# A change to a kernel

A Trainium2 kernel in raw Bass. Each change is traced through the code before it is run; then its result is given, and at the end why.

## The inputs

From the reference program:

~~~python
D_MODEL = 1024
BATCH = 1
SEQ = 2048
DEPTH = 1
CHUNK = 64
CONV_WIDTH = 3
D_CONV = D_MODEL
HEAD_DIM = 64
N_HEADS = D_MODEL // HEAD_DIM
D_RWKV = N_HEADS * HEAD_DIM
DECAY_RANK = 64
AAA_RANK = 64
VMIX_RANK = 32
GATE_RANK = 128
N_EXPERTS = 32
N_GROUPS = 8
EXPERTS_PER_GROUP = N_EXPERTS // N_GROUPS
TOP_K = 2
D_EXPERT = 512
M_BLK = 128
NORM_EPS = 1e-6
LN_X_EPS = 64e-5
N_PLAIN = 3 * D_CONV + 2 * D_MODEL
N_SHIFT = 3 * D_RWKV + DECAY_RANK + AAA_RANK + GATE_RANK
N_IN = N_PLAIN + N_SHIFT
kernel_name = 'hybrid_conv_rwkv7_grouped_moe_trunk'
_drawn_inputs = setup_inputs
def setup_inputs(seed: int = 0) -> dict:
    key = jax.random.key(seed)
    ks = jax.random.split(key, 32)
    f32 = jnp.float32
    nrm = lambda k, shape, scale: jax.random.normal(k, shape, f32) * scale
    inv = lambda n: float(n) ** -0.5
    return {
        'x': nrm(ks[0], (BATCH, SEQ, D_MODEL), 1.0),
        'c': nrm(ks[1], (BATCH, D_MODEL), 1.0),
        'w_ada': nrm(ks[2], (DEPTH, D_MODEL, 6 * D_MODEL), 0.5 * inv(D_MODEL)),
        'b_ada': nrm(ks[3], (DEPTH, 6 * D_MODEL), 0.01),
        'norm1_gain': 1.0 + nrm(ks[4], (DEPTH, D_MODEL), 0.05),
        'norm2_gain': 1.0 + nrm(ks[5], (DEPTH, D_MODEL), 0.05),
        'w_in': nrm(ks[6], (DEPTH, D_MODEL, N_IN), inv(D_MODEL)),
        'token_mu': jax.random.uniform(ks[7], (DEPTH, N_SHIFT), f32),
        'conv_w': nrm(ks[8], (DEPTH, CONV_WIDTH, D_CONV), inv(CONV_WIDTH)),
        'w0': jnp.linspace(-6.0, -1.0, D_RWKV, dtype=f32)[None, :] + nrm(ks[9], (DEPTH, D_RWKV), 0.1),
        'decay_up': nrm(ks[10], (DEPTH, DECAY_RANK, D_RWKV), 0.1 * inv(DECAY_RANK)),
        'a0': nrm(ks[11], (DEPTH, D_RWKV), 0.1),
        'aaa_up': nrm(ks[12], (DEPTH, AAA_RANK, D_RWKV), 0.5 * inv(AAA_RANK)),
        'gate_up': nrm(ks[13], (DEPTH, GATE_RANK, D_RWKV), inv(GATE_RANK)),
        'k_k': 0.85 + nrm(ks[14], (DEPTH, D_RWKV), 0.05),
        'k_a': 1.0 + nrm(ks[15], (DEPTH, D_RWKV), 0.05),
        'r_k': nrm(ks[16], (DEPTH, N_HEADS, HEAD_DIM), 0.1),
        'ln_x_w': 1.0 + nrm(ks[17], (DEPTH, D_RWKV), 0.05),
        'ln_x_b': nrm(ks[18], (DEPTH, D_RWKV), 0.01),
        'vmix_down': nrm(ks[19], (DEPTH - 1, D_MODEL, VMIX_RANK), inv(D_MODEL)),
        'vmix_up': nrm(ks[20], (DEPTH - 1, VMIX_RANK, D_RWKV), inv(VMIX_RANK)),
        'v0': nrm(ks[21], (DEPTH - 1, D_RWKV), 0.1),
        'w_out': nrm(ks[22], (DEPTH, D_MODEL, D_MODEL), inv(D_MODEL)),
        'w_router': nrm(ks[23], (D_MODEL, N_EXPERTS), inv(D_MODEL)),
        'router_bias': nrm(ks[24], (N_EXPERTS,), 0.01),
        'w_expert_in': nrm(ks[25], (DEPTH, N_EXPERTS, D_MODEL, 2 * D_EXPERT), inv(D_MODEL)),
        'w_expert_out': nrm(ks[26], (DEPTH, N_EXPERTS, D_EXPERT, D_MODEL), inv(D_EXPERT)),
        'final_gain': 1.0 + nrm(ks[27], (D_MODEL,), 0.05),
    }
def setup_inputs(seed=0):
    import zlib
    import numpy as np
    out = dict(_drawn_inputs(seed))
    spreads = {}
    factors = {'decay_up': 8.0,
     'a0': 4.535,
     'k_k': 4.097,
     'k_a': 3.375,
     'ln_x_w': 3.959,
     'ln_x_b': 34.188}
    for name, (base, spread) in spreads.items():
        noise = np.random.default_rng([zlib.crc32(name.encode()), seed]).standard_normal(out[name].shape)
        drawn = base * np.exp(spread * noise) if base else spread * noise
        out[name] = __import__('jax').numpy.asarray(drawn.astype(out[name].dtype))
    for name, factor in factors.items():
        out[name] = (out[name] * factor).astype(out[name].dtype)
    return out
~~~

## The kernel

This version passes the check below. Parts that the changes do not touch are left out, as marked.

~~~python
import math
from contextlib import ExitStack
import concourse.bass as bass
from concourse import mybir
F32 = mybir.dt.float32
I32 = mybir.dt.int32
U32 = mybir.dt.uint32
ALU = mybir.AluOpType
ACT = mybir.ActivationFunctionType
AX = mybir.AxisListType
ds = bass.ds
P = 128
D = 1024
KT = D // P
T = 2048
G = 512
NG = T // G
# ... lines 18 to 20 left out
NTILE = T // P
HD = 64
# ... lines 23 to 27 left out
NF = 4
# ... lines 29 to 33 left out
N_PLAIN = 5 * D
RANK_COL = N_PLAIN + 3 * D
# ... lines 36 to 54 left out
PLAN = [(name, lv, b, 0) for what, name, *more in SCHED if what == "use" and 1 in more[1]
        for lv in more[:1] for b in range(2)]
NUSE = len(PLAN)
assert [x[1:] for x in SCHED if x[0] == "hop"] == [(k, c) for c in range(NC) for k in ("x", "u", "sy")]
def pair_of(u):
    return 1 if u[0] in ("LT", "Z", "T") or u[:2] == ("TR", 5) else 0
ON_ACT = [u for u in PLAN if u[0] == "TR"]
ON_DVE = [u for u in PLAN if u[0] != "TR"]
# ... lines 63 to 79 stand in the diff
        for n in "y8_in o_out".split():
            SL[n] = [ctx.enter_context(nc.semaphore(f"{n}{s}")) for s in range(NF)]
        x_rows_in = SL["x_in"] + SL["x5_in"]
        X_USES = NTILE // 2
        w_in_sem = [ctx.enter_context(nc.semaphore(f"w_{n}_in")) for n, _ in COLS]
        def sb(stack, name, shape, dt=F32):
            return stack.enter_context(nc.sbuf_tensor(name, shape, dt))
        def dram(name, shape, dt=F32):
            return nc.dram_tensor(name, shape, dt, kind="Internal").ap()
        rank_s = dram("rank_s", [2, P, T])
        merged_s = dram("merged_s", [D, T])
        x1_s = dram("x1_s", [T, D])
        xn2_s = dram("xn2_s", [T, D])
        ada_s = dram("ada_s", [48, P])
        y_s = dram("y_s", [NBLK * P, D])
        banks = [ctx.enter_context(nc.psum_tensor(f"bank{i}", [P, 512], F32)) for i in range(8)]
        PJ = banks[0:2]
# ... lines 97 to 102 stand in the diff
        tri = sb(ctx, "tri", [P, P])
        mN = sb(ctx, "mN", [P, 2 * HD])
        m0s = sb(ctx, "m0s", [P, HD])
        m0Ts = sb(ctx, "m0Ts", [P, HD])
        mlevs = sb(ctx, "mlevs", [P, 5, HD])
        idents = sb(ctx, "idents", [P, HD])
        PT = sb(ctx, "PT", [P, NQ, KT])
        PT2 = sb(ctx, "PT2", [P, 18])
        om2 = sb(ctx, "om2", [P, 2])
        adaT = sb(ctx, "adaT", [P, 48])
# ... lines 113 to 158 stand in the diff
        LTb = [sb(p4, f"LTb{x}", [P, NC, 2 * HD]) for x in range(2)]
        GKb = [sb(p4, f"GKb{x}", [P, NC, 2 * HD]) for x in range(2)]
        Tm = sb(p4, "Tm", [P, NC, HD])
        Qm = [sb(p4, f"Qm{x}", [P, NC, HD]) for x in range(2)]
        Zm = sb(p4, "Zm", [P, NC, HD])
        Bb = sb(p4, "Bb", [P, NC, HD])
        Kb = sb(p4, "Kb", [P, NC, HD])
        tok = [sb(p4, f"tok{x}", [P, 3, NC, HD]) for x in range(2)]
# ... lines 167 to 266 left out
        w_cols = io["w_in"].rearrange("l (k p) n -> p (l k) n", p=P)
        w_ada = io["w_ada"].rearrange("l (k p) n -> p (l k) n", p=P)
        w_out = io["w_out"].rearrange("l (k p) n -> p (l k) n", p=P)
        x_rows = io["x"].rearrange("b t d -> (b t) d")
        out_rows = out.rearrange("b t d -> (b t) d")
        def rows_of(ap):
            return ap.rearrange("l (r c) -> (l r) c", c=P)
        ada_row_s = ada_s.rearrange("a b -> (a b)").rearrange("(o n) -> o n", o=1)
        def last(i):
# ... lines 276 to 281 stand in the diff
            with eng.Fori(1, NTILE // 2) as h:
                for s in range(2):
                    body(h * 2 + s, s)
        def uses(n):
            return n // 2 + 1
        def tiles8(eng, body):
            for s in range(NF):
                body(s, s)
            with eng.Fori(1, NTILE // NF) as h:
# ... lines 291 to 298 left out
        def wait_gram(eng, i, u):
            eng.wait_ge(S["gram_done"], i * NUSE + use_at[u] + 1)
        def wait_evac(eng, i, u):
            if u in evac_at:
                eng.wait_ge(S["gram_evac"], i * NDV + evac_at[u] + 1)
# ... lines 304 to 307 left out
        def first(i):
            return isinstance(i, int) and i == 0
# ... lines 310 to 318 left out
        def _(sp):
            mu = rows_of(io["token_mu"])
            plain = [mu[0:8, :], mu[8:16, :], mu[16:24, :], rows_of(io["k_k"]), rows_of(io["k_a"]),
                     rows_of(io["a0"]), rows_of(io["w0"]), io["r_k"].rearrange("l (r a) n -> (l r) (a n)", a=2),
                     rows_of(io["ln_x_w"]), rows_of(io["ln_x_b"])]
            plain += [io["conv_w"][:, j, :].rearrange("l (r c) -> (l r) c", c=P) for j in range(3)]
            plain += [rows_of(io["norm1_gain"])]
            for q, rows in enumerate(plain):
                sp.dma_start(rows1[8 * q:8 * q + 8, :], rows).then_inc(S["par_rows"], 16)
# ... lines 328 to 359 stand in the diff
                sp.dma_start(UP[0:64, 0, :], io["decay_up"][0, :, ds(ct * P, P)]).then_inc(S["ups_in"], 16)
# ... lines 361 to 373 stand in the diff
                turn = g == NG - 1 and not final
                if not final:
                    sp.wait_ge(S["zaaa_done"], i + 1)
                    if turn:
                        load_ups(ct + 1)
                    sp.dma_start(WAc[:, :], rank_s[0, :, nxt * G:nxt * G + G]).then_inc(S["wa_in"], 16)
                if turn:
                    for j in range(6):
                        sp.wait_ge(S["proj_done"], i * 8 + j + 1)
                        load_col(j, ct + 1)
                if prior2(i) is not None:
                    sp.wait_ge(S["merged_ready"], i - 1)
                    pct, pg = (ct, g - 2) if g >= 2 else (ct - 1, g + 2)
                    sp.dma_start(merged_s[ds(pct * P, P), pg * G:pg * G + G], mg[:, :]).then_inc(S["merged_out"], 16)
                if not final:
                    sp.wait_ge(S["gup_done"], i + 1)
                    if turn:
                        load_gate(ct + 1)
                    sp.dma_start(GDc[:, :], rank_s[1, :, nxt * G:nxt * G + G]).then_inc(S["gd_in"], 16)
                if turn:
                    for j in (6, 7):
                        sp.wait_ge(S["proj_done"], i * 8 + j + 1)
# ... lines 396 to 398 left out
            with sp.Fori(1, KT - 1) as ct:
                for g in range(NG):
                    load_step(ct, g)
            for g in range(NG):
                load_step(KT - 1, g, final=g == NG - 1)
            for g in (NG - 2, NG - 1):
                sp.wait_ge(S["merged_ready"], STEPS - NG + g + 1)
                sp.dma_start(merged_s[(KT - 1) * P:, g * G:g * G + G], mg[:, :]).then_inc(S["merged_out"], 16)
# ... lines 407 to 412 stand in the diff
                .then_inc(S["bcast_rows"], 16)
            sp.dma_start(brow5[0:1, 3 * D:3 * D + NE], io["router_bias"].rearrange("(o n) -> o n", o=1))\
                .then_inc(S["bcast_rows"], 16)
            mview = merged_s.rearrange("(k p) t -> p k t", p=P)
            def load5(n, s):
                if not (isinstance(n, int) and n < 2):
                    sp.wait_ge(S["mix_done"], n - 1)
                    sp.wait_ge(S["x1_ready"], n - 1)
                sp.dma_start(mT[:, s], mview[:, :, ds(n * P, P)]).then_inc(SL["mT_in"][s], 16)
                sp.dma_start(x5[:, s], x_rows[ds(n * P, P), :]).then_inc(SL["x5_in"][s], 16)
            def store_x1(n, s):
                sp.wait_ge(S["x1_ready"], n + 1)
                sp.dma_start(x1_s[ds(n * P, P), :], x1t[:, s]).then_inc(SL["x1_out"][s], 16)
            def store_xn2(n, s):
                sp.wait_ge(S["xn2_ready"], n + 1)
                sp.dma_start(xn2_s[ds(n * P, P), :], xn2[:, s]).then_inc(SL["xn2_out"][s], 16)
# ... lines 429 to 493 left out
        def _(pool):
# ... lines 495 to 532 left out
                nc.gpsimd.tensor_copy(idxs[:, s:s + 1], IDX[:, ds(n, 1)]).then_inc(S["index_col"], 1)
# ... lines 534 to 544 left out
            for s in range(2):
                pool.wait_ge(SL["y_out"][s], 16 * ((NBLK + 1 - s) // 2))
            def gather8(n, s):
                if not new8(n):
                    pool.wait_ge(S["x2_ready"], n - NF + 1)
                    pool.wait_ge(S["index_col"], NBLK + n - 1)
                nc.gpsimd.tensor_copy(dix[:, s, :], dest[:, :, ds(n, 1)].rearrange("p a b -> p (a b)"))\
                    .then_inc(S["index_col"], 1)
                pool.wait_ge(S["index_col"], NBLK + n + 1)
                nc.gpsimd.tensor_tensor(gate[:, 0:1], gate[:, 1:2], gate[:, 1:2], ALU.add)
                pool.indirect_dma_start(out=ya[:, s], out_offset=None, in_=y_s,
                                        in_offset=bass.IndirectOffsetOnAxis(dix[:, s, 0:1], 0))\
                    .then_inc(SL["y8_in"][s], 16)
                pool.indirect_dma_start(out=yb[:, s], out_offset=None, in_=y_s,
                                        in_offset=bass.IndirectOffsetOnAxis(dix[:, s, 1:2], 0))\
                    .then_inc(SL["y8_in"][s], 16)
            tiles8(pool, gather8)
        @block.tensor
        def _(pe):
            mm, tr = nc.tensor.matmul, nc.tensor.transpose
# ... lines 565 to 599 stand in the diff
                    for k in range(KT):
# ... lines 601 to 606 stand in the diff
                pe.wait_ge(S["wa_in"], i * 16 + 16)
                pe.wait_ge(S["ups_in"], tile_no(i) * 32 + 32)
                if not first(i):
                    pe.wait_ge(S["tok_copied"], i * NTK)
                pe.sem_inc(S["pair_go"])
                mm(SB[:, :], UP[0:64, 0, :], WAc[0:64, :], start=True, stop=True).then_inc(S["zdec_done"], 1)
            def zaaa(i):
                mm(SC[:, :], UP[64:128, 1, :], WAc[64:128, :], start=True, stop=True).then_inc(S["zaaa_done"], 1)
            def sg_transposes(i):
                pe.wait_ge(S["sg_ready"], i + 1)
                if prior2(i) is not None:
                    pe.wait_ge(S["yT_copied"], i - 1)
                if not first(i):
                    pe.wait_ge(S["branch"], i * 3)
                for j in range(4):
                    ins = tr(M0[:, j * P:j * P + P], sg[:, j * P:j * P + P], ident[:, :])
                ins.then_inc(S["sgT_done"], 1)
            def cum(i):
                pe.wait_ge(S["sgT_copied"], i + 1)
                pe.wait_ge(S["a_ready"], i + 1)
# ... lines 627 to 634 left out
                pe.wait_ge(S["gate_in"], tile_no(i) * 16 + 16)
# ... lines 636 to 684 left out
                pe.sem_inc(S["pair_go"])
# ... lines 686 to 692 left out
                pe.sem_inc(S["pair_go"])
# ... lines 694 to 702 left out
                pe.sem_inc(S["pair_go"])
# ... lines 704 to 767 left out
                    pe.sem_inc(S["pair_go"])
# ... lines 769 to 917 left out
            def down(n, s):
# ... lines 919 to 926 left out
                ins.then_inc(S["y2_done"], 1)
# ... lines 928 to 940 left out
            gate_up(NBLK - 1, 0)
            down(NBLK - 2, 1)
            act_T(NBLK - 1, 0)
            down(NBLK - 1, 0)
        @block.scalar
        def _(act):
            def fn(o, i, f, **kw):
# ... lines 948 to 978 stand in the diff
                        act.wait_ge(S["rank_mixed"], n - 1)
                        fn(rsc[:, m, 0:1], rsc[:, m, G:G + 1], ACT.Copy).then_inc(S["rank_carry"], 1)
                        act.wait_ge(S["rank_carry"], n - 1)
                    else:
                        act.wait_ge(S["cleared"], 2)
                    act.wait_ge(S["rank_done"], n + 1)
                    fn(rsc[:, m, 1:G + 1], (M0, M1)[m][:, :], ACT.Copy, scale=PT2[:, 8 + m:9 + m])\
                        .then_inc(S["rank_scaled"], 1)
                    act.wait_ge(S["rank_mixed"], n + 1)
                    if g:
                        act.wait_ge(S["rank_saved"], 32 * g)
                    if m == 0:
                        fn(rout[0:64, 0, :], rmx[0:64, 0, :], ACT.Tanh)
# ... lines 992 to 997 stand in the diff
                    ins = fn(xs[hp, :], bk[hp, 0:HD], ACT.Copy, scale=-1.0)
                ins.then_inc(S["x_copied"], 1)
            def copy_u(q, c):
                act.wait_ge(S["u_done"], q * NC + c + 1)
                for hp, bk in HEADS:
                    ins = fn(ut[hp, :], bk[hp, 0:HD], ACT.Copy)
                ins.then_inc(S["u_copied"], 1)
            def copy_y(q):
                act.wait_ge(S["y_done"], q * NC + NC)
                if not first(q):
                    act.wait_ge(S["merged_ready"], q)
                for hp, bk in Y_HEADS:
                    ins = fn(yT[hp, :], bk[hp, :], ACT.Copy)
                ins.then_inc(S["yT_copied"], 1)
            def centre(q, bk=M1):
                act.wait_ge(S["center_done"], q + 1)
                fn(yc[:, :], bk[:, :], ACT.Copy).then_inc(S["yc_step"], 1)
                fn(sq[:, :], bk[:, :], ACT.Square).then_inc(S["yc_step"], 1)
            def rstd(q, bk=M0):
                act.wait_ge(S["var_done"], q + 1)
                fn(rs[:, :], bk[:, :], ACT.Ln, scale=1.0 / HD, bias=epsc[:, 1:2]).then_inc(S["rs_step"], 1)
                act.wait_ge(S["rs_step"], q * 2 + 1)
# ... lines 1020 to 1120 left out
            def evac5(n, s):
                act.wait_ge(S["tr_done"], 2 * NTILE + n * 2 + 1)
                for k in range(4):
                    ins = fn(h2T[:, s, k, :], SA[:, k * P:k * P + P], ACT.Identity,
                             scale=modc[:, 2, k:k + 1], bias=modc[:, 3, k:k + 1])
# ... lines 1126 to 1138 left out
            def xT_half(n, s):
# ... lines 1140 to 1142 left out
                for k in range(4):
                    ins = fn(xT[:, s, k, :], banks[4][:, k * P:k * P + P], ACT.Identity,
                             scale=modc[:, 2, k:k + 1], bias=modc[:, 3, k:k + 1])
# ... lines 1146 to 1184 left out
        def _(dve):
            V = nc.vector
            links = [0]
            def link(ins):
                links[0] += 1
                ins.then_inc(S["chain"], 1)
                dve.wait_ge(S["chain"], links[0])
# ... lines 1192 to 1217 left out
            link(V.tensor_copy(mN[0:64, 64:128], lx[0:64, 0:64]))
            link(V.tensor_copy(mN[64:128, 64:128], lx[64:128, 64:128]))
            link(V.tensor_tensor(ux[:, :], lx[:, :], ident[:, :], ALU.add))
            link(V.tensor_copy(mN[0:64, 0:64], ux[0:64, 0:64]))
            link(V.tensor_copy(mN[64:128, 0:64], ux[64:128, 64:128]))
            link(V.tensor_scalar(tri[:, :], ux[:, :], DECAY_SCALE, None, ALU.mult))
            link(V.tensor_scalar(ones_bd[:, :], xr[:, :], 64.0, None, ALU.is_lt))
            V.scalar_tensor_tensor(out=center[:, :], in0=ones_bd[:, :], scalar=-1.0 / HD, in1=ident[:, :],
                                   op0=ALU.mult, op1=ALU.add).then_inc(S["consts_ready"], 1)
# ... lines 1227 to 1278 stand in the diff
            V.memset(St[:, :, :], 0.0).then_inc(S["cleared"], 1)
            V.memset(ub[:, :], 0.0).then_inc(S["cleared"], 1)
            def S_update(q, c, p):
                dve.wait_ge(S["s_done"], q * NC + c + 1)
                if c:
                    dve.wait_ge(S["S_updated"], q * NC + c)
                for hp, bk in HEADS:
                    ins = V.scalar_tensor_tensor(out=St[hp, (c + 1) % 2, :], in0=St[hp, c % 2, :],
                                                 scalar=pcs[p][hp, c:c + 1], in1=bk[hp, HD:2 * HD],
                                                 op0=ALU.mult, op1=ALU.add)
                ins.then_inc(S["S_updated"], 1)
            def post(q, p):
                dve.wait_ge(S["rs_step"], q * 2 + 2)
                dve.wait_ge(S["yc_step"], q * 2 + 1)
                V.tensor_tensor(yc[:, :], yc[:, :], rs[:, :], ALU.mult).then_inc(S["post_step"], 1)
                dve.wait_ge(S["post_step"], q * 4 + 1)
                V.tensor_scalar(yc[:, :], yc[:, :], parQ[:, Q_LNW:Q_LNW + 1], parQ[:, Q_LNB:Q_LNB + 1],
                                ALU.mult, ALU.add).then_inc(S["post_step"], 1)
                dve.wait_ge(S["post_step"], q * 4 + 2)
                V.tensor_tensor(yc[:, :], yc[:, :], bv[p][:, :], ALU.add).then_inc(S["post_step"], 1)
                dve.wait_ge(S["post_step"], q * 4 + 3)
                V.tensor_tensor(yc[:, :], yc[:, :], gg[p][:, :], ALU.mult).then_inc(S["post_step"], 1)
# ... lines 1301 to 1303 left out
                V.tensor_tensor(mg[:, :], yc[:, :], conv[p][:, :], ALU.add).then_inc(S["merged_ready"], 1)
            def mixed(i, m, t, q_om):
# ... lines 1306 to 1316 left out
            def step(i, p):
# ... lines 1318 to 1338 left out
                V.tensor_tensor(km[:, :], km[:, :], kt[:, :], ALU.mult).then_inc(S["km_step"], 1)
# ... lines 1340 to 1343 left out
                V.tensor_tensor(rk[:, :], rt[:, :], km[:, :], ALU.mult).then_inc(S["rk_ready"], 1)
                mixed(i, 2, vt, Q_OMV)
                dve.wait_ge(S["norm_done"], i + 1)
                V.tensor_scalar(rn[:, :], M0[:, :], 1e-24, None, ALU.max).then_inc(S["norm_max"], 1)
# ... lines 1348 to 1359 left out
                V.tensor_tensor(AR[p][:, :, 0:HD], c3(rt), Pb[:, :, 1:C + 1], ALU.mult).then_inc(S["operands"], 1)
                V.tensor_copy(pcs[p][:, :], Pb[:, :, C:C + 1].rearrange("p c o -> p (c o)")).then_inc(S["operands"], 1)
                V.tensor_tensor(AR[p][:, :, HD:2 * HD], c3(kk), Pb[:, :, 0:C], ALU.mult).then_inc(S["operands"], 1)
                dve.wait_ge(S["operands"], i * 5 + 3)
                V.tensor_tensor(kk[:, :], kk[:, :], at[:, :], ALU.mult).then_inc(S["b_ready"], 1)
                dve.wait_ge(S["P_step"], i * 2 + 2)
                dve.wait_ge(S["b_ready"], i + 1)
                V.tensor_tensor(Bb[:, :, :], c3(kk), c3(Pinv), ALU.mult).then_inc(S["operands"], 1)
                V.tensor_tensor(Kb[:, :, :], c3(km), c3(Pinv), ALU.mult).then_inc(S["operands"], 1)
# ... lines 1369 to 1375 left out
                V.tensor_tensor(ub[:, 2:G + 2], PJ[0][:, :], chs[:, :], ALU.mult).then_inc(S["u_made"], 1)
                dve.wait_ge(S["u_made"], i + 1)
                V.tensor_scalar(cg[:, :], ub[:, 0:G], par[:, Q_CW0:Q_CW0 + 1], None, ALU.mult).then_inc(S["conv_step"], 1)
# ... lines 1379 to 1386 left out
                V.tensor_tensor(cg[:, :], PJ[1][:, :], cg[:, :], ALU.mult).then_inc(S["cb_gated"], 1)
# ... lines 1388 to 1392 left out
                V.tensor_tensor(conv[p][:, :], cg[:, :], chs[:, :], ALU.mult).then_inc(S["branch"], 1)
                dve.wait_ge(S["gates"], i * 2 + 2)
                dve.wait_ge(S["gup_done"], i + 1)
                V.tensor_tensor(gg[p][:, :], M1[:, :], gg[p][:, :], ALU.mult).then_inc(S["branch"], 1)
                dve.wait_ge(S["bonus_done"], i + 1)
                V.tensor_tensor(bv[p][:, :], M0[:, :], vt[:, :], ALU.mult).then_inc(S["branch"], 1)
                def evacuate(u):
                    kind, lv, b, h = u
                    wait_gram(dve, i, u)
                    bk = bank(u)[:, 0:4 * HD].rearrange("p (c t) -> p c t", t=HD)
# ... lines 1403 to 1422 left out
                    V.tensor_tensor(Tm[:, :, :], Tm[:, :, :], over8(idents[:, :]), ALU.add).then_inc(S["T_seeded"], 1)
# ... lines 1424 to 1430 left out
                def hats(M, n):
# ... lines 1432 to 1468 left out
                V.tensor_copy(dst[:, at_:at_ + wd], PJ[n % 2][:, 0:wd]).then_inc(S["bcast_ready"], 1)
# ... lines 1470 to 1482 left out
                V.tensor_tensor(x1t[:, s], x1t[:, s], x5[:, s], ALU.add).then_inc(S["x1_ready"], 1)
# ... lines 1484 to 1488 left out
                V.tensor_scalar(xn2[:, s], x1t[:, s], st5[:, s, 2:3], None, ALU.mult).then_inc(S["xn2_ready"], 1)
# ... lines 1490 to 1576 left out
            V.tensor_copy(blk[0:1, :], bf[0:1, :]).then_inc(S["blk_ready"], 1)
# ... lines 1578 to 1583 left out
            V.tensor_copy(e32[4][0:1, 0:1], s16[0][0:1, 0:1]).then_inc(S["dest_ready"], 1)
# ... lines 1585 to 1595 left out
            V.tensor_copy(IDX[:, :], SD[:, 0:NB]).then_inc(S["idx_ready"], 1)
# ... lines 1597 to 1606 left out
                V.tensor_tensor(gsig[:, s], banks[0][:, :], gsig[:, s], ALU.mult).then_inc(S["silu_ready"], 1)
# ... lines 1608 to 1610 left out
                V.tensor_tensor(actb[:, s], banks[1][:, :], gsig[:, s], ALU.mult).then_inc(S["act_ready"], 1)
# ... lines 1612 to 1663 left out
def kernel(**inputs):
# ... lines 1665 to 1669 left out
    arrays, io = {}, {}
    for name in _INS:
        a = _np.ascontiguousarray(inputs[name])
        arrays[f"in_{name}_dram"] = a
        io[name] = nc.dram_tensor(f"in_{name}_dram", a.shape, _mybir.dt.from_np(a.dtype), kind="ExternalInput").ap()
# ... lines 1675 to 1678 left out
~~~

## The check

Each version is built for the chip and then run in the instruction-level simulator with its race detector on. The run must end, and the outputs must be finite and agree with the reference within bounds. A version can fail by a data race, a semaphore race, a deadlock, NaN or inf, wrong values, a read of memory that it has not written, or a refusal by the build. The simulator fills memory that was never written with NaN and refuses most reads of bytes that still belong to an earlier tile.

## Change 1, to the kernel above

~~~diff
--- before.py
+++ after.py
@@ -63,17 +63,17 @@
 def build(nc, io, out):
     ctx = ExitStack()
     with ctx:
-        names = """consts_ready c_sig cond_ready par_rows par_T par_ready ada_done ada_row ada_T mod_ready
-        xn_ready rw_in parq_step rank_done rank_carry rank_scaled rank_mixed rank_out rank_saved cleared
-        ups_in gate_in wa_in gd_in par_step zdec_done zaaa_done sgT_done cum_done norm_done center_done
-        var_done gup_done bonus_done proj_done sg_ready a_ready carry_saved sgT_copied ksq_ready norm_max
-        rk_ready rkbd_ready kk_ready b_ready ch_copied u_carry u_made cb_gated x_done u_done s_done y_done
-        x_copied u_copied S_updated S_init yT_copied merged_ready merged_out gram_done gram_evac T_seeded
-        Q_half Q_seeded tok_copied wo_in bcast_rows bcast_done bcast_ready mix_done mixed x1_ready xn2_ready
-        logit_done logit_copied aff_ready rank_mm hot_ready idx_mm idx_ready dest_ready blk_ready gu_done
-        sig_ready silu_ready act_ready actT_done actT_ready y2_done y_dve y12 x2_ready o_ready shift_scaled
-        shifted operands gates branch km_step rn_step P_step hats rs_step yc_step post_step conv_step sumsq
-        ln_done rstd tr_done T_act T_dve index_col chain patterns ada_trip pair_go""".split()
+        names = """consts_ready c_sig cond_ready par_rows par_T par_ready ada_done ada_row ada_T ada_col
+        mod_ready xn_ready rw_in parq_step rank_done rank_carry rank_scaled rank_mixed rank_out rank_saved
+        cleared ups_in gate_in wa_in gd_in par_step zdec_done zaaa_done sgT_done cum_done norm_done
+        center_done var_done gup_done bonus_done proj_done sg_ready a_ready carry_saved sgT_copied ksq_ready
+        norm_max rk_ready rkbd_ready kk_ready b_ready ch_copied u_carry u_made cb_gated x_done u_done s_done
+        y_done x_copied u_copied S_updated S_init yT_copied merged_ready merged_out gram_done gram_evac
+        T_seeded Q_half Q_seeded tok_copied wo_in bcast_rows bcast_done bcast_ready mix_done mixed x1_ready
+        xn2_ready logit_done logit_copied aff_ready rank_mm hot_ready idx_mm idx_ready dest_ready blk_ready
+        gu_done sig_ready silu_ready act_ready actT_done actT_ready y2_done y_dve y12 x2_ready o_ready
+        shift_scaled shifted operands gates branch km_step rn_step P_step hats rs_step yc_step post_step
+        conv_step sumsq ln_done rstd tr_done T_act T_dve index_col chain patterns ada_trip pair_go""".split()
         S = {n: ctx.enter_context(nc.semaphore(n)) for n in names}
         by_slot = "ada_w x_in mT_in x5_in x1_out xn2_out wi_in wo_e_in xg_in y_out".split()
         SL = {n: [ctx.enter_context(nc.semaphore(f"{n}{s}")) for s in range(2)] for n in by_slot}
@@ -97,6 +97,7 @@
         M0, M1 = banks[2], banks[3]
         SA, SB, SC, SD = banks[4], banks[5], banks[6], banks[7]
         PAIRS = [(SD, SA), (SB, SC)]
+        TB = [PJ[0], PJ[1], SA, SB]
         ident = sb(ctx, "ident", [P, P])
         ones_bd = sb(ctx, "ones_bd", [P, P])
         center = sb(ctx, "center", [P, P])
@@ -113,46 +114,46 @@
         modc = sb(ctx, "modc", [P, 4, KT])
         epsc = sb(ctx, "epsc", [P, 4])
         nz = sb(ctx, "nz", [P, NG])
+        ada48 = sb(ctx, "ada48", [48, P])
         main = ctx.enter_context(ExitStack())
+        hT = sb(main, "hT", [P, KT, T])
+        w = sb(main, "w", [P, 8, KT, P])
+        UP = sb(main, "UP", [P, 3, P])
+        WAc = sb(main, "WAc", [P, G])
+        GDc = sb(main, "GDc", [P, G])
         p1 = ExitStack()
         rows1 = sb(p1, "rows1", [112, P])
-        rows2 = sb(p1, "rows2", [18, P])
-        brow = sb(p1, "brow", [1, 48 * P])
+        rows2 = sb(p1, "rows2", [66, P])
         csig = sb(p1, "csig", [P, KT])
-        cond = sb(p1, "cond", [P, KT])
+        cond = sb(p1, "cond", [P, KT, 32])
+        bT = sb(p1, "bT", [P, 48])
         adaw = sb(p1, "adaw", [P, 2, KT, 512])
-        adarow = sb(p1, "adarow", [1, 48 * P])
-        ada48 = sb(p1, "ada48", [48, P])
-        iop = sb(p1, "iop", [P, P], I32)
-        iof = sb(p1, "iof", [P, P], I32)
-        xr = sb(p1, "xr", [P, P])
-        low = sb(p1, "low", [P, P])
-        upp = sb(p1, "upp", [P, P])
-        lx = sb(p1, "lx", [P, P])
-        ux = sb(p1, "ux", [P, P])
-        geq = sb(p1, "geq", [P, 8, P])
-        gequ = sb(p1, "gequ", [P, 3, P])
-        m0n = sb(p1, "m0n", [P, P])
-        m0Tn = sb(p1, "m0Tn", [P, P])
-        mlev = sb(p1, "mlev", [P, 5, P])
-        p1.close()
-        hT = sb(main, "hT", [P, KT, T])
+        adar = sb(p1, "adar", [P, 2, P])
+        xt = sb(p1, "xt", [P, 2, 4, D])
+        xsq = sb(p1, "xsq", [P, D])
+        xst = sb(p1, "xst", [P, 3, NTILE])
         p2 = ExitStack()
-        xt = sb(p2, "xt", [P, 2, D])
-        xsq = sb(p2, "xsq", [P, D])
-        xst = sb(p2, "xst", [P, 2, 4])
+        iop = sb(p2, "iop", [P, P], I32)
+        iof = sb(p2, "iof", [P, P], I32)
+        xr = sb(p2, "xr", [P, P])
+        low = sb(p2, "low", [P, P])
+        upp = sb(p2, "upp", [P, P])
+        lx = sb(p2, "lx", [P, P])
+        ux = sb(p2, "ux", [P, P])
+        geq = sb(p2, "geq", [P, 8, P])
+        gequ = sb(p2, "gequ", [P, 3, P])
+        m0n = sb(p2, "m0n", [P, P])
+        m0Tn = sb(p2, "m0Tn", [P, P])
+        mlev = sb(p2, "mlev", [P, 5, P])
+        p2.close()
         p3 = ExitStack()
         wrank = sb(p3, "wrank", [P, KT, 256])
         rsc = sb(p3, "rsc", [P, 2, G + 1])
         rmx = sb(p3, "rmx", [P, 2, G])
         rout = sb(p3, "rout", [P, 2, G])
         p3.close()
-        p2.close()
+        p1.close()
         p4 = ExitStack()
-        w = sb(p4, "w", [P, 8, KT, P])
-        UP = sb(p4, "UP", [P, 3, P])
-        WAc = sb(p4, "WAc", [P, G])
-        GDc = sb(p4, "GDc", [P, G])
         par = sb(p4, "par", [P, NQ])
         parQ = sb(p4, "parQ", [P, NQ])
         AR = [sb(p4, f"AR{x}", [P, NC, 2 * HD]) for x in range(2)]
@@ -276,6 +277,7 @@
             return isinstance(i, int)
         e_in = io["w_expert_in"]
         e_out = io["w_expert_out"]
+        ADA_OF = [(4, 5), (6, 7), (8, 9), (10, 11)]
         def pairs(eng, body):
             for s in range(2):
                 body(s, s)
@@ -328,32 +330,21 @@
             sp.dma_start(rows2[0:8, :], rows_of(io["norm2_gain"])).then_inc(S["par_rows"], 16)
             sp.dma_start(rows2[8:10, :], mu[24:26, :]).then_inc(S["par_rows"], 16)
             sp.dma_start(rows2[10:18, :], rows_of(io["c"])).then_inc(S["par_rows"], 16)
-            sp.dma_start(brow[0:1, :], io["b_ada"]).then_inc(S["par_rows"], 16)
-            for n in range(12):
+            sp.dma_start(rows2[18:66, :], rows_of(io["b_ada"])).then_inc(S["par_rows"], 16)
+            def load_ada(n):
                 if n >= 2:
                     sp.wait_ge(S["ada_done"], n - 1)
                 sp.dma_start(adaw[:, n % 2], w_ada[:, :, 512 * n:512 * n + 512]).then_inc(SL["ada_w"][n % 2], 16)
-            sp.wait_ge(S["ada_row"], 12)
-            sp.dma_start(ada_row_s, adarow[0:1, :]).then_inc(S["ada_trip"], 16)
-            sp.wait_ge(S["ada_trip"], 16)
-            sp.dma_start(ada48[:, :], ada_s).then_inc(S["ada_trip"], 16)
-            sp.wait_ge(S["mod_ready"], 1)
-            sp.wait_ge(S["par_ready"], 1)
-            sp.wait_ge(S["consts_ready"], 1)
-            def load_x(n, s):
-                if not last_pair_free(n):
-                    sp.wait_ge(S["tr_done"], (n - 2) * 2 + 2)
-                sp.dma_start(xt[:, s], x_rows[ds(n * P, P), :]).then_inc(SL["x_in"][s], 16)
-            def last_pair_free(n):
-                return isinstance(n, int)
-            pairs(sp, load_x)
-            sp.wait_ge(S["tr_done"], 2 * NTILE)
-            sp.dma_start(wrank[:, :, :], w_cols[:, :, RANK_COL:RANK_COL + 256]).then_inc(S["rw_in"], 16)
-            for g in range(NG):
+            def load_x(g):
+                if g >= 2:
+                    sp.wait_ge(S["tr_done"], 8 * (g - 1))
+                for t in range(4):
+                    sp.dma_start(xt[:, g % 2, t], x_rows[(4 * g + t) * P:(4 * g + t + 1) * P, :])\
+                        .then_inc(SL["x_in"][g % 2], 16)
+            def save_rank(g):
                 sp.wait_ge(S["rank_out"], 2 * g + 2)
                 for m in range(2):
                     sp.dma_start(rank_s[m, :, G * g:G * g + G], rout[:, m]).then_inc(S["rank_saved"], 16)
-            sp.wait_ge(S["rank_saved"], 32 * NG)
             def load_col(j, ct):
                 sp.dma_start(w[:, j], w_cols[:, :, ds(ct * P + COLS[j][1], P)]).then_inc(w_in_sem[j], 16)
             def load_ups(ct):
@@ -361,13 +352,34 @@
                 sp.dma_start(UP[64:128, 1, :], io["aaa_up"][0, :, ds(ct * P, P)]).then_inc(S["ups_in"], 16)
             def load_gate(ct):
                 sp.dma_start(UP[:, 2, :], io["gate_up"][0, :, ds(ct * P, P)]).then_inc(S["gate_in"], 16)
+            load_ada(0)
+            load_ada(1)
+            load_x(0)
+            load_ada(2)
+            load_ada(3)
+            load_x(1)
+            sp.wait_ge(S["consts_ready"], 1)
+            sp.dma_start(wrank[:, :, :], w_cols[:, :, RANK_COL:RANK_COL + 256]).then_inc(S["rw_in"], 16)
+            load_ada(4)
+            load_ada(5)
+            load_x(2)
+            load_x(3)
             load_ups(0)
-            sp.dma_start(WAc[:, :], rank_s[0, :, 0:G]).then_inc(S["wa_in"], 16)
+            load_gate(0)
             for j in range(8):
                 load_col(j, 0)
-                if j == 1:
-                    load_gate(0)
+            for g in range(NG):
+                save_rank(g)
+                if g == 0:
+                    sp.wait_ge(S["rank_saved"], 32)
+                    sp.dma_start(WAc[:, :], rank_s[0, :, 0:G]).then_inc(S["wa_in"], 16)
                     sp.dma_start(GDc[:, :], rank_s[1, :, 0:G]).then_inc(S["gd_in"], 16)
+                if g + 1 < NG:
+                    for n in ADA_OF[g + 1]:
+                        load_ada(n)
+            sp.wait_ge(S["ada_row"], 13)
+            sp.dma_start(ada_s, ada48[:, :]).then_inc(S["ada_trip"], 16)
+            sp.wait_ge(S["rank_saved"], 32 * NG)
             def load_step(ct, g, final=False):
                 i = ct * NG + g
                 nxt = (g + 1) % NG
@@ -407,6 +419,7 @@
             sp.wait_ge(S["merged_out"], 16 * STEPS)
             sp.dma_start(wo[:, :, :], w_out).then_inc(S["wo_in"], 16)
             sp.dma_start(wr[:, :, :], io["w_router"].rearrange("(k p) e -> p k e", p=P)).then_inc(S["wo_in"], 16)
+            sp.wait_ge(S["ada_trip"], 16)
             sp.dma_start(brow5[0:1, 0:D], ada_row_s[:, 2 * D:3 * D]).then_inc(S["bcast_rows"], 16)
             sp.dma_start(brow5[0:1, D:2 * D], ada_row_s[:, 5 * D:6 * D]).then_inc(S["bcast_rows"], 16)
             sp.dma_start(brow5[0:1, 2 * D:3 * D], io["final_gain"].rearrange("(o n) -> o n", o=1))\
@@ -565,35 +578,35 @@
             pe.wait_ge(S["patterns"], 6)
             pe.wait_ge(S["par_rows"], 16 * 18)
             tr(PJ[0][:, 0:112], rows1[:, :], ident[0:112, 0:112])
-            tr(PJ[1][:, 0:18], rows2[:, :], ident[0:18, 0:18]).then_inc(S["par_T"], 1)
+            tr(PJ[1][:, 0:66], rows2[:, :], ident[0:66, 0:66]).then_inc(S["par_T"], 1)
             pe.wait_ge(S["cond_ready"], 1)
-            for n in range(12):
+            def ada(n):
                 pe.wait_ge(SL["ada_w"][n % 2], 16 * (n // 2 + 1))
                 if n >= 2:
-                    pe.wait_ge(S["ada_row"], n - 1)
-                bk = (M0, M1)[n % 2]
+                    pe.wait_ge(S["ada_col"], n - 1)
+                bk = (SC, SD)[n % 2]
                 for k in range(KT):
-                    ins = mm(bk[0:1, :], cond[:, k:k + 1], adaw[:, n % 2, k, :], start=k == 0, stop=k == KT - 1)
+                    for j in range(4):
+                        ins = mm(bk[32 * j:32 * j + 32, 0:P], cond[:, k, :], adaw[:, n % 2, k, P * j:P * j + P],
+                                 start=k == 0, stop=k == KT - 1)
                 ins.then_inc(S["ada_done"], 1)
-            pe.wait_ge(S["ada_trip"], 32)
-            tr(SA[:, 0:48], ada48[:, :], ident[0:48, 0:48]).then_inc(S["ada_T"], 1)
-            def transpose_x(n, s):
-                pe.wait_ge(S["xn_ready"], n + 1)
-                if not first(n):
-                    pe.wait_ge(S["T_act"], n)
-                for k in range(4):
-                    ins = tr(PJ[0][:, k * P:k * P + P], xt[:, s, k * P:k * P + P], ident[:, :])
-                ins.then_inc(S["tr_done"], 1)
-                if not first(n):
-                    pe.wait_ge(S["T_dve"], n)
-                for k in range(4, 8):
-                    ins = tr(PJ[1][:, (k - 4) * P:(k - 3) * P], xt[:, s, k * P:k * P + P], ident[:, :])
-                ins.then_inc(S["tr_done"], 1)
-            pairs(pe, transpose_x)
-            pe.wait_ge(S["rw_in"], 16)
-            pe.wait_ge(S["T_act"], NTILE)
-            pe.wait_ge(S["T_dve"], NTILE)
-            for g in range(NG):
+            def ada_columns(n):
+                pe.wait_ge(S["ada_row"], n + 1)
+                tr((SC, SD)[n % 2][:, P:2 * P], adar[:, n % 2, :], ident[:, :]).then_inc(S["ada_T"], 1)
+            def transpose_x(g):
+                pe.wait_ge(S["xn_ready"], 4 * g + 4)
+                for k in range(KT):
+                    n = KT * g + k
+                    if n >= 4:
+                        pe.wait_ge((S["T_act"], S["T_dve"])[k % 2], (n - 4) // 2 + 1)
+                    for t in range(4):
+                        ins = tr(TB[k % 4][:, t * P:t * P + P], xt[:, g % 2, t, k * P:k * P + P], ident[:, :])
+                    ins.then_inc(S["tr_done"], 1)
+            def rank(g):
+                if g == 0:
+                    pe.wait_ge(S["rw_in"], 16)
+                pe.wait_ge(S["T_act"], 4 * g + 4)
+                pe.wait_ge(S["T_dve"], 4 * g + 4)
                 for m in range(2):
                     if g:
                         pe.wait_ge(S["rank_mixed"], 2 * (g - 1) + m + 1)
@@ -601,6 +614,28 @@
                         ins = mm((M0, M1)[m][:, :], wrank[:, k, m * P:m * P + P], hT[:, k, g * G:g * G + G],
                                  start=k == 0, stop=k == KT - 1)
                     ins.then_inc(S["rank_done"], 1)
+            for n in range(4):
+                ada(n)
+                if n:
+                    ada_columns(n - 1)
+            ada_columns(3)
+            transpose_x(0)
+            for g in range(NG):
+                if g + 1 < NG:
+                    if g:
+                        for n in ADA_OF[g - 1]:
+                            ada(n)
+                        for n in ADA_OF[g - 1]:
+                            ada_columns(n)
+                    transpose_x(g + 1)
+                rank(g)
+            for f in (2, 3):
+                for n in ADA_OF[f]:
+                    ada(n)
+                for n in ADA_OF[f]:
+                    ada_columns(n)
+            pe.wait_ge(S["ada_col"], 12)
+            tr(SA[0:48, 0:P], adaT[:, :], ident[:, :]).then_inc(S["ada_T"], 1)
             def tile_no(i):
                 return i // NG
             def zdec(i):
@@ -948,31 +983,24 @@
                 return nc.scalar.activation(o, i, f, **kw)
             act.wait_ge(S["par_ready"], 1)
             fn(csig[:, :], PT2[:, 10:18], ACT.Sigmoid).then_inc(S["c_sig"], 1)
-            def norm_x(n, s):
-                act.wait_ge(SL["x_in"][s], uses(n) * 16)
-                if not first(n):
-                    act.wait_ge(S["sumsq"], n)
-                fn(xsq[:, :], xt[:, s], ACT.Square, accum_out=xst[:, s, 0:1]).then_inc(S["sumsq"], 1)
-                act.wait_ge(S["sumsq"], n + 1)
-                fn(xst[:, s, 1:2], xst[:, s, 0:1], ACT.Ln, scale=1.0 / D, bias=epsc[:, 0:1]).then_inc(S["ln_done"], 1)
-                act.wait_ge(S["ln_done"], n + 1)
-                fn(xst[:, s, 2:3], xst[:, s, 1:2], ACT.Exp, scale=-0.5).then_inc(S["rstd"], 1)
-            def evac_x(n):
-                act.wait_ge(S["tr_done"], n * 2 + 1)
-                for k in range(4):
-                    ins = fn(hT[:, k, ds(n * P, P)], PJ[0][:, k * P:k * P + P], ACT.Identity,
-                             scale=modc[:, 0, k:k + 1], bias=modc[:, 1, k:k + 1])
-                ins.then_inc(S["T_act"], 1)
-            act.wait_ge(S["mod_ready"], 1)
-            norm_x(0, 0)
-            norm_x(1, 1)
-            evac_x(0)
-            with act.Fori(1, NTILE // 2) as h:
-                for s in range(2):
-                    norm_x(h * 2 + s, s)
-                    evac_x(h * 2 + s - 1)
-            evac_x(NTILE - 1)
-            for g in range(NG):
+            def norm_x(g):
+                act.wait_ge(SL["x_in"][g % 2], 64 * (g // 2 + 1))
+                for t in range(4):
+                    n = 4 * g + t
+                    if n:
+                        act.wait_ge(S["sumsq"], n)
+                    fn(xsq[:, :], xt[:, g % 2, t], ACT.Square, accum_out=xst[:, 0, n:n + 1]).then_inc(S["sumsq"], 1)
+                act.wait_ge(S["sumsq"], 4 * g + 4)
+                cols = slice(4 * g, 4 * g + 4)
+                fn(xst[:, 1, cols], xst[:, 0, cols], ACT.Ln, scale=1.0 / D, bias=epsc[:, 0:1]).then_inc(S["ln_done"], 4)
+                act.wait_ge(S["ln_done"], 4 * g + 4)
+                fn(xst[:, 2, cols], xst[:, 1, cols], ACT.Exp, scale=-0.5).then_inc(S["rstd"], 4)
+            def evac_x(g):
+                for k in range(0, KT, 2):
+                    act.wait_ge(S["tr_done"], KT * g + k + 1)
+                    fn(hT[:, k, g * G:g * G + G], TB[k % 4][:, :], ACT.Identity,
+                       scale=modc[:, 0, k:k + 1], bias=modc[:, 1, k:k + 1]).then_inc(S["T_act"], 1)
+            def rank(g):
                 for m in range(2):
                     n = 2 * g + m
                     if g:
@@ -992,6 +1020,16 @@
                         fn(rout[64:128, 0, :], rmx[64:128, 0, :], ACT.Copy).then_inc(S["rank_out"], 1)
                     else:
                         fn(rout[:, 1, :], rmx[:, 1, :], ACT.Sigmoid).then_inc(S["rank_out"], 1)
+            norm_x(0)
+            norm_x(1)
+            act.wait_ge(S["mod_ready"], 1)
+            evac_x(0)
+            for g in range(NG):
+                if g + 1 < NG:
+                    evac_x(g + 1)
+                if g + 2 < NG:
+                    norm_x(g + 2)
+                rank(g)
             def copy_x(q, c):
                 act.wait_ge(S["x_done"], q * NC + c + 1)
                 for hp, bk in HEADS:
@@ -1227,52 +1265,81 @@
             dve.wait_ge(S["par_T"], 1)
             link(V.tensor_copy(PT[:, 0:NLOAD, :], PJ[0][:, 0:112].rearrange("p (q c) -> p q c", c=KT)))
             link(V.tensor_copy(PT2[:, :], PJ[1][:, 0:18]))
+            V.tensor_copy(bT[:, :], PJ[1][:, 18:66])
             V.tensor_scalar(om2[:, :], PT2[:, 8:10], -1.0, 1.0, ALU.mult, ALU.add)
             V.tensor_scalar(PT[:, Q_OMR:Q_OMV + 1, :], PT[:, Q_MUR:Q_MUV + 1, :], -1.0, 1.0, ALU.mult, ALU.add)
             V.tensor_scalar(PT[:, Q_OKA, :], PT[:, Q_KA, :], -1.0, 1.0, ALU.mult, ALU.add).then_inc(S["par_ready"], 1)
             dve.wait_ge(S["c_sig"], 1)
-            V.tensor_tensor(cond[:, :], csig[:, :], PT2[:, 10:18], ALU.mult).then_inc(S["cond_ready"], 1)
-            dve.wait_ge(S["par_rows"], 288)
-            for n in range(12):
+            V.tensor_tensor(cond[:, :, :], csig[:, :].unsqueeze(2).to_broadcast([P, KT, 32]),
+                            PT2[:, 10:18].unsqueeze(2).to_broadcast([P, KT, 32]), ALU.mult)\
+                .then_inc(S["cond_ready"], 1)
+            def ada(n):
                 dve.wait_ge(S["ada_done"], n + 1)
-                V.tensor_tensor(adarow[0:1, 512 * n:512 * n + 512], (M0, M1)[n % 2][0:1, :],
-                                brow[0:1, 512 * n:512 * n + 512], ALU.add).then_inc(S["ada_row"], 1)
-            dve.wait_ge(S["ada_T"], 1)
-            link(V.tensor_copy(adaT[:, :], SA[:, 0:48]))
+                if n >= 2:
+                    dve.wait_ge(S["ada_T"], n - 1)
+                V.tensor_copy(adar[:, n % 2, :], (SC, SD)[n % 2][:, 0:P]).then_inc(S["ada_row"], 1)
+            def ada_columns(n):
+                dve.wait_ge(S["ada_T"], n + 1)
+                V.tensor_tensor(adaT[:, 4 * n:4 * n + 4].unsqueeze(2),
+                                (SC, SD)[n % 2][:, P:2 * P].rearrange("p (j q) -> p j q", q=32)[:, :, 0:1],
+                                bT[:, 4 * n:4 * n + 4].unsqueeze(2), ALU.add).then_inc(S["ada_col"], 1)
+            def scale_x(g):
+                dve.wait_ge(S["rstd"], 4 * g + 4)
+                for t in range(4):
+                    V.tensor_scalar(xt[:, g % 2, t], xt[:, g % 2, t], xst[:, 2, 4 * g + t:4 * g + t + 1], None, ALU.mult)\
+                        .then_inc(S["xn_ready"], 1)
+            def evac_x(g):
+                for k in range(1, KT, 2):
+                    dve.wait_ge(S["tr_done"], KT * g + k + 1)
+                    V.tensor_scalar(hT[:, k, g * G:g * G + G], TB[k % 4][:, :], modc[:, 0, k:k + 1],
+                                    modc[:, 1, k:k + 1], ALU.mult, ALU.add).then_inc(S["T_dve"], 1)
+            def rank(g):
+                for m in range(2):
+                    n = 2 * g + m
+                    dve.wait_ge(S["rank_scaled"], n + 1)
+                    if n >= 2:
+                        dve.wait_ge(S["rank_out"], n - 1)
+                    V.scalar_tensor_tensor(out=rmx[:, m], in0=(M0, M1)[m][:, :], scalar=om2[:, m:m + 1],
+                                           in1=rsc[:, m, 0:G], op0=ALU.mult, op1=ALU.add).then_inc(S["rank_mixed"], 1)
+            dve.wait_ge(S["consts_ready"], 1)
+            V.memset(rsc[:, 0, 0:1], 0.0).then_inc(S["cleared"], 1)
+            V.memset(rsc[:, 1, 0:1], 0.0).then_inc(S["cleared"], 1)
+            for n in range(4):
+                if n == 3:
+                    scale_x(0)
+                ada(n)
+                if n:
+                    ada_columns(n - 1)
+            ada_columns(3)
+            dve.wait_ge(S["ada_col"], 4)
             link(V.tensor_scalar(modc[:, 0, :], adaT[:, 8:16], 1.0, None, ALU.add))
             link(V.tensor_tensor(modc[:, 0, :], modc[:, 0, :], PT[:, Q_N1, :], ALU.mult))
-            link(V.tensor_copy(modc[:, 1, :], adaT[:, 0:8]))
+            V.tensor_copy(modc[:, 1, :], adaT[:, 0:8]).then_inc(S["mod_ready"], 1)
+            dve.wait_ge(S["mod_ready"], 1)
+            scale_x(1)
+            evac_x(0)
+            for g in range(NG):
+                if g + 1 < NG:
+                    if g:
+                        for n in ADA_OF[g - 1]:
+                            ada(n)
+                        for n in ADA_OF[g - 1]:
+                            ada_columns(n)
+                    evac_x(g + 1)
+                if g + 2 < NG:
+                    scale_x(g + 2)
+                rank(g)
+            for f in (2, 3):
+                for n in ADA_OF[f]:
+                    ada(n)
+                for n in ADA_OF[f]:
+                    ada_columns(n)
+            dve.wait_ge(S["ada_col"], 12)
             link(V.tensor_scalar(modc[:, 2, :], adaT[:, 32:40], 1.0, None, ALU.add))
             link(V.tensor_tensor(modc[:, 2, :], modc[:, 2, :], PT2[:, 0:8], ALU.mult))
-            V.tensor_copy(modc[:, 3, :], adaT[:, 24:32]).then_inc(S["mod_ready"], 1)
-            def scale_x(n, s):
-                dve.wait_ge(S["rstd"], n + 1)
-                V.tensor_scalar(xt[:, s], xt[:, s], xst[:, s, 2:3], None, ALU.mult).then_inc(S["xn_ready"], 1)
-            def evac_x(n):
-                dve.wait_ge(S["tr_done"], n * 2 + 2)
-                for k in range(4):
-                    ins = V.tensor_scalar(hT[:, 4 + k, ds(n * P, P)], PJ[1][:, k * P:k * P + P],
-                                          modc[:, 0, 4 + k:5 + k], modc[:, 1, 4 + k:5 + k], ALU.mult, ALU.add)
-                ins.then_inc(S["T_dve"], 1)
-            dve.wait_ge(S["mod_ready"], 1)
-            scale_x(0, 0)
-            scale_x(1, 1)
-            evac_x(0)
-            with dve.Fori(1, NTILE // 2) as h:
-                for s in range(2):
-                    scale_x(h * 2 + s, s)
-                    evac_x(h * 2 + s - 1)
-            evac_x(NTILE - 1)
-            dve.wait_ge(S["tr_done"], 2 * NTILE)
-            V.memset(rsc[:, 0, 0:1], 0.0).then_inc(S["cleared"], 1)
-            V.memset(rsc[:, 1, 0:1], 0.0).then_inc(S["cleared"], 1)
-            for n in range(2 * NG):
-                m = n % 2
-                dve.wait_ge(S["rank_scaled"], n + 1)
-                if n >= 2:
-                    dve.wait_ge(S["rank_out"], n - 1)
-                V.scalar_tensor_tensor(out=rmx[:, m], in0=(M0, M1)[m][:, :], scalar=om2[:, m:m + 1],
-                                       in1=rsc[:, m, 0:G], op0=ALU.mult, op1=ALU.add).then_inc(S["rank_mixed"], 1)
+            V.tensor_copy(modc[:, 3, :], adaT[:, 24:32])
+            dve.wait_ge(S["ada_T"], 13)
+            V.tensor_copy(ada48[:, :], SA[0:48, 0:P]).then_inc(S["ada_row"], 1)
             dve.wait_ge(S["rank_saved"], 32 * NG)
             V.memset(T3[:, :, :], 0.0)
             V.memset(Pb[:, :, 0:1], 1.0).then_inc(S["cleared"], 1)
~~~

### Trace

1. Hunks in order.
   - Names: `ada_col` is added.
   - PSUM: `TB` = PJ0, PJ1, SA, SB.
   - SBUF: `ada48` moves to ctx. `hT`, `w`, `UP`, `WAc`, `GDc` move to the front of `main`. p1 now holds `cond` [P,KT,32], `bT`, `adar`, `xt` [P,2,4,D]. p2 (mask scratch) and p3 (rank) share bytes above p1.
   - `ADA_OF` is new.
   - SP: loads are interleaved, `ada_s` is written from `ada48`, and `brow5` waits on `ada_trip`.
   - PE: ada is split over four column tiles of SC/SD, x is transposed in groups of 512, and rank is interleaved.
   - ACT and DVE: matching orders, with `mod_ready` raised earlier.

2. Space. Main is 64 + 32 + 1.5 + 2 + 2 = 101.5 KiB. p1 is about 0.5 + 0.5 + 1 + 0.2 + 32 + 1 + 32 + 4 + 0.2 = 71.5 KiB. p3 is 8 + 4 + 4 + 4 = 20 KiB. The printed ctx tiles add several KiB. The sum is near 200 KiB against about 208 KiB usable. p4 loses exactly what main gained, so that phase grows only by `ada48`, 512 bytes. No overflow shows.

3. p2/p3 overlap. `wrank` lies over `iop` and its neighbours. SP waits `consts_ready` 1 before that load, and DVE waits it before the `rsc` memsets. `rmx` and `rout` are written later still. The increment sits on `center`, the last constant op before `par_T`.

4. Parameter rows. 14 plain loads plus norm2, mu, c and b_ada make 18, matching `16 * 18`. `rows2[18:66]` transposes to PJ1 columns 18:66 and is copied to `bT`. Is `bT` ordered before `ada_columns(0)`? Its copy has no semaphore, but a later DVE op raises `par_ready`, ACT answers with `c_sig`, and DVE waits for that. VectorE is strict FIFO, so this closes.

5. Ada matmul layout. Each j writes partitions 32j..32j+31, columns 0:128 of SC or SD, K=128, M=32. Could `start` of one j clear another's bits? The Trainium skill's PSUM page limits the clear to the bank times the quadrants written, and each j owns one quadrant. All share one full row tile and differ only in column tile, which may access a bank together. Values: `adar` row 32j holds chunk column 128j+q, so after transpose column 32j holds it. The `[:, :, 0:1]` view picks j=0..3 into `adaT[:, 4n+j]`, and `bT` has the same index.

6. Ada bank hazards. `ada(2)` waits `ada_col` 1, so SC has been read both times for n=0. The transpose for n waits `ada_row` n+1, so the DVE copy is done before PE writes that bank. DVE `ada(n)` waits `ada_T` n-1, freeing `adar[:, n%2]`. For n=10 these give `ada_col` 9 and `ada_T` 9, both covering n=8.
   `load_ada(n)` waits `ada_done` n-1, which frees its slot.

7. x slots. `load_x(2)` waits `tr_done` 8 (group 0) and `load_x(3)` waits 16. Four DMAs give 64 per group, and ACT waits 64, 64, 128, 128. Slot reuse follows the consumer, so another group's increments cannot satisfy the wait early. Final totals equal the old: `x_in` 128 per slot, `tr_done` 32, `T_act`, `T_dve`, `sumsq` and `rstd` 16.

8. Transpose banks. For n=4, PE waits `T_act` 1; n=5, `T_dve` 1; n=8, `T_act` 3, which is the evacuation of n=4; n=31, `T_dve` 14, the read of n=27. ACT reads only PJ0/SA and DVE only PJ1/SB. Each output is 4×128 = 512 fp32, one bank. `rank(g)` waits 4g+4 of both counts before reading `hT`.

9. Deadlock, start. PE runs ada0, ada1, col0, ada2, col1, ada3, col2, col3. DVE runs the same order with `scale_x(0)` before ada3. That needs `rstd` 4 from `norm_x(0)`, and its load precedes `load_ada(2)`. `norm_x(1)` needs `load_x(1)`, behind `load_ada(3)`, which waits `ada_done` 2; PE supplies this with nothing from ACT after `c_sig`. ACT then gets `mod_ready`.

10. Deadlock, middle and end. SP blocks in `save_rank(0)` with ada 4, 5 and x 2, 3 already issued. PE, ACT and DVE finish `rank(0)`, then PE runs ada4/5. `load_ada(6)` waits `ada_done` 5 and proceeds. `load_ada(10)` waits 9. Is `rank(3)` stuck behind it? ACT needs `rank_saved` 96, from `save_rank(2)`, already issued, so PE reaches ada8. Then ada 10 and 11 load, `save_rank(3)` follows, and `ada_row` reaches 13. No cycle is found.

11. Rank interleaving. The first `WAc` read waits `rank_saved` 32, exactly both stores of g=0. `save_rank(1)` is not yet issued then. ACT waits `rank_saved` 32g before rewriting `rout`. `rsc` carry waits are unchanged, and `cleared` 2 is raised earlier.

12. Modulation. `modc` 0/1 need `adaT` 0:16 and DVE waits `ada_col` 4. `modc` 2/3 use 24:40 after 12. The final transpose waits `ada_col` 12 and DVE reads SA after `ada_T` 13. `ada_s` is stored before `ada_trip` 16, and `brow5` waits for it.

13. Entry to p4. Before, `wa_in` implied `rank_saved` 128; now it implies 32. Could step 0 overwrite `rout` in flight, or SA before the `ada48` copy? PE writes SB and SC first, whose reads closed with `T_dve` 16 and `ada_col` 12. M0 is written after `sg_ready`, raised on ACT after its last `rank_mixed` wait. DVE's first p4 writes follow `rank_saved` 128. ACT's step code is left out. Decay and a-gate activations would need biases from p4's `par`/`parQ`, filled by DVE after that same wait, but this is not printed.

14. `ln_done` and `rstd` use `then_inc(..., 4)` on compute instructions. The overview page of the Trainium skill says compute semaphores increment by 1. If the builder took that literally it would refuse. No printed check does so, and the waits at 4g+4 are consistent with 4. `epsc` is now read after only `par_ready`. Its writer is left out, though `par_ready` follows PE's `patterns` 6 and the earlier DVE work.

15. Weighing. No certain fault appears. The riskiest new access is ACT's first p4 write against the last `rout` store, closed on the DVE side by `dve.wait_ge(S["rank_saved"], 32 * NG)` and on ACT only through unseen lines. Second is the increment of 4. The forecast is that the version passes.

Verdict before the run: it passes the check (chance of passing: 76 in 100).

### Result

The version passed the check. It also gave the right result on a Trainium2 chip.

## Why change 1 passed

A near version failed with a data race:

~~~text
PsumBankConflict: PSUM bank conflict (core 0): PE WRITE(bank6) and the earlier DVE READ(bank6) both use PSUM bank 6, partitions 0-31, and nothing orders them: the earlier instruction is DVE instruction #55 and engine PE is only synchronized with DVE instructions through #53.
Prior Instruction I-7921 : DVE TensorTensor wait:S[ada_T]>=1 out=[dt.float32@adaT_set:[[48, 128], [1, 4]]] in=[dt.float32@bank6_set+128:[[512, 128], [32, 4]], dt.float32@bT_set:[[48, 128], [1, 4]]] op=AluOpType.add  update:S[ada_col]++1
[cut]
~~~

From that version to this one:

~~~diff
--- before.py
+++ after.py
@@ -584,5 +584,5 @@
                 pe.wait_ge(SL["ada_w"][n % 2], 16 * (n // 2 + 1))
                 if n >= 2:
-                    pe.wait_ge(S["ada_row"], n - 1)
+                    pe.wait_ge(S["ada_col"], n - 1)
                 bk = (SC, SD)[n % 2]
                 for k in range(KT):
@@ -593,6 +593,4 @@
             def ada_columns(n):
                 pe.wait_ge(S["ada_row"], n + 1)
-                if n >= 2:
-                    pe.wait_ge(S["ada_col"], n - 1)
                 tr((SC, SD)[n % 2][:, P:2 * P], adar[:, n % 2, :], ident[:, :]).then_inc(S["ada_T"], 1)
             def transpose_x(g):
~~~

The riskiest place is the reuse of SC and SD. Each bank holds two things: the matmul result in columns 0:128 and the transposed result in `[:, P:2 * P]`. DVE therefore reads the bank twice for each n, raising `ada_row` and then `ada_col`. What keeps it right is that `ada(n)` now waits `pe.wait_ge(S["ada_col"], n - 1)`, the second read of n-2.

The near version waited `ada_row` n-1 there, which covers only the first read. Its `ada_col` wait stood in `ada_columns`, after the matmuls had already written the bank. The message fits. I-7921 waits `ada_T` >= 1, reads bank6 (SC) at +128 and raises `ada_col`, so it is `ada_columns(0)`. DVE's order is copy 0, copy 1, columns 0. `ada_row` >= 1 covers #53, copy 0, while the read is #55. The PE writer is likely the first matmul of `ada(2)`; the message is cut.

The columns differ, but the rule goes by bank and quadrant. Both the message and the PSUM skill page state this. The other wait could be dropped from `ada_columns(n)`, because `ada(n)` runs earlier on PE with the same count.

The trace in hindsight. The forecast was right. Step 6 decided it: "`ada(2)` waits `ada_col` 1, so SC has been read both times for n=0" is exactly the order that the near version lacked. Recounted: `load_x` waits 8 and 16, `tr_done` totals 32, and n=31 waits `T_dve` 14. The result settles the doubt of step 14: `then_inc(..., 4)` is accepted by the build, and the chip gave the right result. It also settles the space estimate of step 2, whose total was only approximate. Step 13 rested on left-out ACT lines and never closed its own question on SA before the `ada48` copy; the race detector reports nothing there. Step 14's writer of `epsc` is left out too. Step 15 ranked the `rout` store as riskiest and passed over the SC/SD reuse.

To carry over. When a PSUM bank holds two results in different columns, check that the next PE write into it waits for the last read of the whole bank, and that this wait stands before the first write and not only before the second.
